# A change to a kernel

A Trainium2 kernel in Tile for eight cores. Each change is traced through the code before it is run; then its result is given, and at the end why.

## The inputs

From the reference program:

~~~python
D_MODEL = 1024
BATCH = 1
SEQ = 512
DEPTH = 1
CHUNK = 64
D_MIX = D_MODEL
D_LRU = D_MIX // 2
D_SGU = D_MIX - D_LRU
LRU_HEADS = 8
LRU_HEAD_DIM = D_LRU // LRU_HEADS
CONV_WIDTH = 4
LRU_C = 8.0
SGU_HEADS = 8
SGU_HEAD_DIM = D_SGU // SGU_HEADS
SGU_BLOCK = 128
N_GROUPS = 4
EXPERTS_PER_GROUP = 8
N_EXPERTS = N_GROUPS * EXPERTS_PER_GROUP
TOP_K = 2
D_EXPERT = D_MODEL // 2
MOE_BLOCK = 512
EPS = 1e-6
kernel_name = "hybrid_rglru_gmlp_hmoe_block"
_drawn_inputs = setup_float32
def setup_float32(seed: int = 0) -> dict:
    key = jax.random.key(0)
    ks = jax.random.split(key, 32)
    f32 = jnp.float32
    L = DEPTH
    nrm = lambda k, shape, scale: jax.random.normal(k, shape, f32) * scale
    gain = lambda k, shape: 1.0 + 0.01 * jax.random.normal(k, shape, f32)
    base = jax.random.uniform(ks[10], (L, D_LRU), f32, 0.9, 0.999) ** (1.0 / LRU_C)
    lru_lambda = jnp.log(base) - jnp.log1p(-base)
    return {
        "x": nrm(ks[0], (BATCH, SEQ, D_MODEL), 1.0),
        "c": nrm(ks[1], (BATCH, D_MODEL), 1.0),
        "ada_w": nrm(ks[2], (L, D_MODEL, 6 * D_MODEL), D_MODEL ** -0.5),
        "ada_b": nrm(ks[3], (L, 6 * D_MODEL), 0.01),
        "norm1_g": gain(ks[4], (L, D_MODEL)),
        "w_in": nrm(ks[5], (L, D_MODEL, 2 * D_MIX), D_MODEL ** -0.5),
        "conv_w": nrm(ks[6], (L, CONV_WIDTH, D_LRU), CONV_WIDTH ** -0.5),
        "conv_b": nrm(ks[7], (L, D_LRU), 0.01),
        "gate_a_w": nrm(ks[8], (L, LRU_HEADS, LRU_HEAD_DIM, LRU_HEAD_DIM), LRU_HEAD_DIM ** -0.5),
        "gate_a_b": nrm(ks[9], (L, D_LRU), 0.01),
        "gate_i_w": nrm(ks[11], (L, LRU_HEADS, LRU_HEAD_DIM, LRU_HEAD_DIM), LRU_HEAD_DIM ** -0.5),
        "gate_i_b": nrm(ks[12], (L, D_LRU), 0.01),
        "lru_lambda": lru_lambda,
        "sgu_ln_g": gain(ks[13], (L, D_SGU)),
        "sgu_ln_b": nrm(ks[14], (L, D_SGU), 0.01),
        "sgu_w": nrm(ks[15], (L, SGU_HEADS, SGU_BLOCK, SGU_BLOCK), SGU_BLOCK ** -0.5),
        "sgu_b": gain(ks[16], (L, SGU_HEADS, SGU_BLOCK)),
        "w_out": nrm(ks[17], (L, D_MIX, D_MODEL), D_MIX ** -0.5),
        "norm2_g": gain(ks[18], (L, D_MODEL)),
        "router_group_w": nrm(ks[19], (L, D_MODEL, N_GROUPS), D_MODEL ** -0.5),
        "router_group_b": nrm(ks[20], (L, N_GROUPS), 0.01),
        "router_expert_w": nrm(ks[21], (L, D_MODEL, N_EXPERTS), D_MODEL ** -0.5),
        "router_expert_b": nrm(ks[22], (L, N_EXPERTS), 0.01),
        "expert_w1": nrm(ks[23], (L, N_EXPERTS, D_MODEL, D_EXPERT), D_MODEL ** -0.5),
        "expert_w3": nrm(ks[24], (L, N_EXPERTS, D_MODEL, D_EXPERT), D_MODEL ** -0.5),
        "expert_w2": nrm(ks[25], (L, N_EXPERTS, D_EXPERT, D_MODEL), D_EXPERT ** -0.5),
        "final_g": gain(ks[26], (D_MODEL,)),
    }
def setup_float32(seed=0):
    import zlib
    import numpy as np
    out = dict(_drawn_inputs(seed))
    spreads = {}
    factors = {'norm1_g': 12.86,
     'conv_b': 28.624,
     'gate_a_b': 64.0,
     'gate_i_b': 195.792,
     'sgu_ln_g': 200.0,
     'sgu_ln_b': 200.0,
     'sgu_b': 64.0,
     'norm2_g': 35.219,
     'router_group_b': 29.417,
     'router_expert_b': 118.173,
     'final_g': 164.374}
    for name, (base, spread) in spreads.items():
        noise = np.random.default_rng([zlib.crc32(name.encode()), seed]).standard_normal(out[name].shape)
        drawn = base * np.exp(spread * noise) if base else spread * noise
        out[name] = __import__('jax').numpy.asarray(drawn.astype(out[name].dtype))
    for name, factor in factors.items():
        out[name] = (out[name] * factor).astype(out[name].dtype)
    return out
def setup_inputs():
    return {k: jnp.asarray(v).astype(jnp.bfloat16) for k, v in setup_float32(0).items()}
~~~

## The kernel

This version passes the check below. Parts that the changes do not touch are left out, as marked.

~~~python
import math
import concourse.bass as bass
from concourse import mybir
BF = mybir.dt.bfloat16
F32 = mybir.dt.float32
ACT = mybir.ActivationFunctionType
OP = mybir.AluOpType
AX = mybir.AxisListType
ENG = mybir.EngineType
EPS = 1e-6
CAP = 72
OFF = 128 - CAP
OV = 2 * CAP - 128
LIM = CAP
YG = 28
HG = 38
def input_shard_spec():
    ax = ("core_a", "core_b", "hbm")
    return {
        "expert_w1": (None, ax, None, None),
        "expert_w3": (None, ax, None, None),
        "expert_w2": (None, ax, None, None),
# ... lines 23 to 36 left out
def kernel(tc, ins, outs):
    nc = tc.nc
    ins = {k: v[tuple(slice(None) for _ in v.shape)] for k, v in ins.items()}
    V, S, G, T = nc.vector, nc.scalar, nc.gpsimd, nc.tensor
    with tc.sbuf_pool(name="sb", bufs=1) as pool, tc.psum_pool(name="ps", bufs=8) as pp:
        def sb(name, shape, dt=F32, tag=None):
            return pool.tile(shape, dt, name=name, tag=tag or name)
        def bank(name, dt=F32):
            return pp.tile([128, 512 if dt == F32 else 1024], dt, name=name, tag="bank")
        loads = []
        g2d = nc.dram_tensor("g2d", [3072], F32)
        g2d = g2d[:]
        def after(i, j):
            tc.add_manual_dep(i.ins, j.ins.name, mybir.DependencyInfo(mybir.DependencyClass.Sync, mybir.DependencyReason.DATA))
        def ld(out, in_, depth=None, eng=None):
            i = (eng or nc.sync).dma_start(out=out, in_=in_)
            if depth:
                if len(loads) >= depth:
                    after(i, loads[-depth])
                loads.append(i)
            return i
# ... lines 58 to 66 left out
        with tc.collective(replica_groups=[list(range(8))],
# ... lines 68 to 71 left out
            def send(i, dst, src, rep=None, rea=None, sizes=None):
                kw = dict(repeat=rep) if rep else dict(rearrange=rea)
                if sizes:
                    kw["sizes"] = sizes
                return cc.remote_dma_broadcast_einops(dst, src, remote_sem=cc.sems[i], **kw)
            def got(i, inc, dst):
                cc.wait_inc(cc.sems[i], inc, acquire=[dst])
# ... lines 79 to 91 left out
            lngb = sb("lngb", [128, 2, 64], BF)
            wr = sb("wr", [128, 8, 36], BF)
            rb = sb("rb", [64, 36], BF)
            def small():
                def l(out, in_):
                    ld(out, in_, eng=nc.gpsimd)
                l(vecs[0:48], ins["ada_b"][0].rearrange("(m p) -> m p", p=128))
                l(vecs[48:56], ins["norm1_g"][0].rearrange("(m p) -> m p", p=128))
                l(vecs[56:64], ins["norm2_g"][0].rearrange("(m p) -> m p", p=128))
            def l_sgub():
                ld(sgub[:], ins["sgu_b"][0], eng=nc.gpsimd)
            def small2():
                def l(out, in_):
                    ld(out, in_, eng=nc.gpsimd)
# ... lines 106 to 110 left out
                l(sguw[:], ins["sgu_w"][0, 0])
                l(lngb[:, 0], ins["sgu_ln_g"].broadcast_to([128, 64]))
                l(lngb[:, 1], ins["sgu_ln_b"].broadcast_to([128, 64]))
                l(wr[:, :, 0:4], ins["router_group_w"][0].rearrange("(k p) g -> p k g", p=128))
                l(wr[:, :, 4:36], ins["router_expert_w"][0].rearrange("(k p) g -> p k g", p=128))
                l(rb[:, 0:4], ins["router_group_b"].broadcast_to([64, 4]))
                l(rb[:, 4:36], ins["router_expert_b"].broadcast_to([64, 32]))
            win = sb("win", [128, 8, 4, 64], BF)
            wv = ins["w_in"][0].rearrange("(k p) (q c) -> p k q c", p=128, q=4)
            def winld(k, e, p):
                ld(win[:, k], wv[:, k, :, bass.ds(p * 64, 64)], eng=e)
# ... lines 122 to 124 left out
            D = 4
            for i in range(4):
                ld(ada[:, 2048 + 1024 * i:3072 + 1024 * i], ins["ada_w"][0][:, 2048 + 1024 * i:3072 + 1024 * i], D)
            wout = sb("wout", [128, 8, 1024], BF)
            for rr in range(4):
                for h in range(2):
                    wo = ins["w_out"][0, 512 * h:512 * h + 512].rearrange("(r c) d -> c r d", c=64)
                    ld(wout[64 * h:64 * h + 64, 2 * rr:2 * rr + 2], wo[:, 2 * rr:2 * rr + 2], D)
            w1, w3, w2 = {}, {}, {}
            def loadw(e, tag1, tag3, between=None):
                for dst, name, tag in ((w1, "w1", tag1), (w3, "w3", tag3)):
                    t = sb("%s_%d" % (name, e), [128, 8, 512], BF, tag=tag)
                    src = ins["expert_" + name][0, e].rearrange("(k p) f -> p k f", p=128)
                    for i in range(4):
                        if between and name == "w1" and i == 2:
                            between()
                        ld(t[:, 2 * i:2 * i + 2], src[:, 2 * i:2 * i + 2], D)
                    dst[e] = t
# ... lines 143 to 147 left out
            def warm(n, w=512):
                for i in range(n):
                    T.matmul(pw[:, 0:w], wz[:, 0:128], wz[:, 0:w], start=True, stop=True)
# ... lines 151 to 181 left out
            V.tensor_scalar(th[:], th[:], 1.0, None, OP.add)
            V.reciprocal(th[:], th[:])
            cond2 = sb("cond2", [128, 2], BF)
            V.tensor_mul(cond2[:, 0:1], th[:], ccol[:])
# ... lines 186 to 209 left out
            def turnx(nn, k, eng):
                pst = bank("pst", BF)
                for kk in range(2):
                    for n in range(2):
                        T.transpose(pst[:, 256 * kk + 128 * n:256 * kk + 128 * n + 128],
                                    xt[:, 2 * nn + n, 128 * (k + kk):128 * (k + kk) + 128], idb[:])
                eng(xT[:, k:k + 2, 256 * nn:256 * nn + 256], pst[:, 0:512].rearrange("p (a b) -> p a b", a=2))
            def ssqx(nn, n, eng):
                a = ssq[:, 2 * nn + n:2 * nn + n + 1]
                if eng is V:
                    V.scalar_tensor_tensor(wp2[:], xt[:, 2 * nn + n], 1.0, xt[:, 2 * nn + n], OP.mult, OP.mult, accum_out=a)
                else:
                    S.activation(junk[:], xt[:, 2 * nn + n], ACT.Square, accum_out=a)
            def rstdx(nn):
                r = rstd[:, 2 * nn:2 * nn + 2]
                S.activation(r, ssq[:, 2 * nn:2 * nn + 2], ACT.Ln, scale=1.0 / 1024, bias=cst[:, 0:1])
                S.activation(r, r, ACT.Exp, scale=-0.5)
# ... lines 227 to 246 left out
            def hi(k):
                if k < 3:
                    V.tensor_scalar(wp[:, 0, k], winf[:, k], sg1[:, k:k + 1], None, OP.mult)
                else:
                    S.activation(wp[:, 0, k], winf[:, k], ACT.Copy, scale=sg1[:, k:k + 1])
            def lo(k):
                V.scalar_tensor_tensor(wp[:, 1, k], winf[:, k], sg1[:, k:k + 1], wp[:, 0, k], OP.mult, OP.subtract)
            psuv = [bank("psuv0"), None]
            def uvmm(k, hf):
                for n in range(2):
                    for hl in range(2):
                        T.matmul(psuv[hf][:, 128 * n:128 * n + 128], xT[:, k, 256 * hf + 128 * n:256 * hf + 128 * n + 128], wp[:, hl, k, 128:256],
                                 start=(k == 0 and n == 0 and hl == 0), stop=(k == 7 and hl == 1), skip_group_check=True)
            psz = [bank("psz0"), None]
            def zmm(k, hf):
                for hl in range(2):
                    T.matmul(psz[hf][:, 0:256], wp[:, hl, k, 0:128], xT[:, k, 256 * hf:256 * hf + 256],
                             start=(k == 0 and hl == 0), stop=(k == 7 and hl == 1))
            psR = bank("psR")
            Rb = sb("Rb", [128, 512])
            def rmm(hf):
                for n in (2 * hf, 2 * hf + 1):
                    T.matmul(psR[:, 128 * n:128 * n + 128], rstd[:, n:n + 1].broadcast_to([128, 128]), idf[:], start=True, stop=True)
            hi(0)
            hi(1)
# ... lines 272 to 333 left out
            Y = sb("Y", [128, 8, 128], BF)
            Yv = Y[:].rearrange("p s (h t) -> p s h t", h=2)
            H = [slice(0, 256), slice(256, 512)]
            def conv(hf):
                c, o = H[hf], 256 * hf
                V.tensor_mul(q[:, 3 + o:259 + o], psz[hf][:, 0:256], Rb[:, c])
                S.activation(xc[:, c], q[0:64, 3 + o:259 + o], ACT.Identity, scale=ch[:, 3:4], bias=cbias[:])
            def conv2(hf):
                c, o = H[hf], 256 * hf
                for k in range(3):
                    V.scalar_tensor_tensor(xc[:, c], q[0:64, o + k:o + k + 256], ch[:, k:k + 1], xc[:, c], OP.mult, OP.add)
            def geluz(hf):
                c, o = H[hf], 256 * hf
                S.activation(gg[:, c], q[64:128, 3 + o:259 + o], ACT.Gelu_apprx_tanh, bias=bch[64:128, 0:1])
            psgt = [None, None]
            def gatemm(hf):
                c = H[hf]
                psgt[hf] = bank("psgate")
                T.matmul(psgt[hf][0:64, 0:256], gw[:, 0], xcb[:, c], start=True, stop=True)
                T.matmul(psgt[hf][0:64, 256:512], gw[:, 1], xcb[:, c], start=True, stop=True)
            def gatetanh(hf):
                c = H[hf]
                S.activation(tr[:, c], psgt[hf][0:64, 0:256], ACT.Tanh, scale=0.5, bias=hb[:, 0:1])
                S.activation(ti[:, c], psgt[hf][0:64, 256:512], ACT.Tanh, scale=0.5, bias=hb[:, 1:2])
            ys = sb("ys", [128, 2, 4, 128], BF)
            G.memset(ys[:, :, :, 0:64], 0.0)
            psuv[1] = bank("psuv1")
            psz[1] = bank("psz1")
            U, W = slice(0, 64), slice(64, 128)
            uv = sb("uv", [128, 4, 128])
            buv = sb("buv", [128, 128])
            def uvz(n):
                V.scalar_tensor_tensor(uv[:, n], psuv[n // 2][:, 128 * (n % 2):128 * (n % 2) + 128], rstd[:, n:n + 1], buv[:], OP.mult, OP.add)
            for k in range(3):
                uvmm(k, 1)
            T.matmul(psb2[:, 0:128], bch[:, 1:2].broadcast_to([128, 128]), idf[:], start=True, stop=True)
            conv(0)
            V.tensor_copy(buv[:], psb2[:, 0:128])
            uvz(0)
            uvz(1)
            conv2(0)
            G.tensor_copy(xcb[:, H[0]], xc[:, H[0]])
            S.preload_act_table_set("gelu_apprx_tanh_and_others")
            T.transpose(psv2[:, 128:256], sguw[:], idb[:])
            for k in range(3, 8):
                uvmm(k, 1)
            rmm(1)
            for k in range(8):
                zmm(k, 1)
                if k == 5:
                    gatemm(0)
            pidG = nc.gpsimd.partition_id()
            xTo = sb("xTo", [128, 8, 64], BF)
            G.tensor_copy(xTo[:], xT[:, :, bass.ds(pidG * 64, 64)])
            uvz(2)
            uvz(3)
            S.copy(Rb[:, H[1]], psR[:, H[1]])
            S.activation(uv[:, :, W], uv[:, :, W], ACT.Gelu_apprx_tanh)
            geluz(0)
            gatetanh(0)
            wsT = sb("wsT", [128, 128], BF)
            V.tensor_copy(wsT[:], psv2[:, 128:256])
            V.memset(wsT[64:128, 0:64], 0.0)
            stat = sb("stat", [128, 2, 4])
            vsq = sb("vsq", [128, 64])
            for n in range(4):
                V.scalar_tensor_tensor(vsq[:], uv[:, n, W], 1.0, uv[:, n, W], OP.mult, OP.mult, accum_out=stat[:, 1, n:n + 1])
            V.tensor_reduce(out=stat[:, 0], in_=uv[:, :, W], axis=AX.X, op=OP.add)
            incS = send(1, statA[:], stat[:].rearrange("p a b -> p (a b)"), rep="R p f -> S p R f")
            psrs = bank("psrs")
            T.matmul(psrs[:, 0:1], wsT[:], onesb[:, 0:1], start=True, stop=True)
            G.tensor_mul(ti[:, H[0]], ti[:, H[0]], xc[:, H[0]])
            G.tensor_add(ti[:, H[0]], ti[:, H[0]], xc[:, H[0]])
            conv(1)
            S.activation(uv[:, :, U], uv[:, :, U], ACT.Gelu_apprx_tanh)
            conv2(1)
            V.tensor_copy(xcb[:, H[1]], xc[:, H[1]])
            geluz(1)
            S.preload_act_table_set("exp_and_others")
            gatemm(1)
            rsum = sb("rsum", [128, 1])
            V.tensor_copy(rsum[:], psrs[:, 0:1])
            Bic = sb("Bic", [128, 64])
            V.tensor_scalar(Bic[:], lngb[:, 1], rsum[:], cv[:, 64:65], OP.mult, OP.add)
            lng = sb("lng", [128, 64])
            V.tensor_scalar(lng[:], lngb[:, 0], math.sqrt(512.0), None, OP.mult)
            ug = sb("ug", [128, 4, 64])
            ub = sb("ub", [128, 4, 64])
            G.tensor_mul(ug[:], uv[:, :, U], lng[:].unsqueeze(1).broadcast_to([128, 4, 64]))
            psmB = bank("psmB")
            for m in range(32):
                T.matmul(psmB[:, 2 * m:2 * m + 2], ada[:, 2048 + 128 * m:2048 + 128 * m + 128], cond2[:], start=True, stop=True)
            S.activation(av[:, H[0]], tr[:, H[0]], ACT.Exp, scale=hn[:], bias=hn[:])
            got(1, incS, statA[:])
            mom = sb("mom", [128, 2, 4])
            V.tensor_reduce(out=mom[:].rearrange("p a b -> p (a b)"), in_=statA[:].rearrange("p r f -> p f r"), axis=AX.X, op=OP.add)
            var = sb("var", [128, 4])
            V.tensor_mul(var[:], mom[:, 0], mom[:, 0])
            V.scalar_tensor_tensor(var[:], var[:], -1.0 / 512, mom[:, 1], OP.mult, OP.add)
            V.tensor_scalar(var[:], var[:], 0.0, 512 * EPS, OP.max, OP.add)
            G.tensor_tensor(var[:], var[:], mh[:], OP.pow)
            S.activation(mul[:, H[0]], av[:, H[0]], ACT.Square)
            V.tensor_scalar(mom[:, 0], mom[:, 0], 1.0 / 512, None, OP.mult)
            S.activation(tr[:, H[1]], psgt[1][0:64, 0:256], ACT.Tanh, scale=0.5, bias=hb[:, 0:1])
            S.activation(av[:, H[1]], tr[:, H[1]], ACT.Exp, scale=hn[:], bias=hn[:])
            S.activation(ti[:, H[1]], psgt[1][0:64, 256:512], ACT.Tanh, scale=0.5, bias=hb[:, 1:2])
            partB = sb("partB", [128, 32])
            V.tensor_reduce(out=partB[:], in_=psmB[:, 0:64].rearrange("p (m t) -> p m t", t=2), axis=AX.X, op=OP.add)
            incB = send(2, modB[:], partB[:], rep="R p f -> S p R f")
            S.preload_act_table_set("sqrt_and_others")
            G.tensor_mul(mul[:, H[1]], av[:, H[1]], av[:, H[1]])
            G.tensor_mul(ub[:], uv[:, :, U], Bic[:].unsqueeze(1).broadcast_to([128, 4, 64]))
            vh = sb("vh", [128, 4, 64])
            V.tensor_scalar(mul[:, H[0]], mul[:, H[0]], 1.0, None, OP.min)
            S.activation(mul[:, H[0]], mul[:, H[0]], ACT.Sqrt, scale=-0.25, bias=cst[0:64, 1:2])
            V.scalar_tensor_tensor(ti[:, H[1]], ti[:, H[1]], 1.0, xc[:, H[1]], OP.add, OP.mult)
            for n in range(4):
                if n == 2:
                    V.tensor_scalar(mul[:, H[1]], mul[:, H[1]], 1.0, None, OP.min)
                    S.activation(mul[:, H[1]], mul[:, H[1]], ACT.Sqrt, scale=-0.25, bias=cst[0:64, 1:2])
                V.tensor_scalar(vh[:, n], uv[:, n, W], mom[:, 0, n:n + 1], var[:, n:n + 1], OP.subtract, OP.mult)
            vhl = sb("vhl", [128, 2, 256], BF)
            vhf = vh[:].rearrange("p a b -> p (a b)")
            V.tensor_copy(vhl[:, 0], vhf)
            V.tensor_sub(vhl[:, 1], vhf, vhl[:, 0])
            pss = bank("pss")
            T.matmul(pss[:, 0:256], wsT[:], vhl[:, 0], start=True, stop=False)
            T.matmul(pss[:, 0:256], wsT[:], vhl[:, 1], start=False, stop=True)
            G.tensor_mul(mul[:, H[0]], mul[:, H[0]], ti[:, H[0]])
            V.tensor_mul(mul[:, H[1]], mul[:, H[1]], ti[:, H[1]])
            V.tensor_tensor_scan(hs[:, H[0]], av[:, H[0]], mul[:, H[0]], 0.0, OP.mult, OP.add)
            G.tensor_mul(gg[:, H[0]], hs[:, H[0]], gg[:, H[0]])
            V.tensor_mul(ug[:], ug[:], pss[:, 0:256].rearrange("p (a b) -> p a b", a=4))
            V.tensor_add(ug[:], ug[:], ub[:])
            V.tensor_copy(ys[:, 0, :, 64:128], ug[:])
            G.tensor_sub(ys[:, 1, :, 64:128], ug[:], ys[:, 0, :, 64:128])
            warm(16, 128)
            psy = [bank("psy", BF) for hl in range(2)]
            for hl in range(2):
                if hl:
                    warm(1)
                for n in range(4):
                    T.transpose(psy[hl][:, 128 * n:128 * n + 128], ys[:, hl, n], idb[:])
            V.tensor_tensor_scan(hs[:, H[1]], av[:, H[1]], mul[:, H[1]], hs[:, 255:256], OP.mult, OP.add)
            gv = [gg[:, H[hf]].rearrange("p (s t) -> p s t", s=4) for hf in range(2)]
            S.copy(Yv[0:64, 0:4, 0], gv[0])
            G.tensor_sub(Yv[0:64, 0:4, 1], gv[0], Yv[0:64, 0:4, 0])
            S.copy(Yv[64:128, :, 0], psy[0][64:128, 0:512].rearrange("p (s t) -> p s t", s=8))
            V.tensor_mul(gg[:, H[1]], hs[:, H[1]], gg[:, H[1]])
            S.copy(Yv[64:128, :, 1], psy[1][64:128, 0:512].rearrange("p (s t) -> p s t", s=8))
            V.tensor_copy(Yv[0:64, 4:8, 0], gv[1])
            iY = V.tensor_sub(Yv[0:64, 4:8, 1], gv[1], Yv[0:64, 4:8, 0])
            incY = send(3, Yall[:], Y[:], rea="R p S f -> S p R f")
            S.preload_act_table_set("natural_log_exp_and_others")
            got(2, incB, modB[:])
            mB = sb("mB", [128, 32])
            iB = V.tensor_reduce(out=mB[:], in_=modB[:].rearrange("p r f -> p f r"), axis=AX.X, op=OP.add)
            after(loads[YG], iB)
            V.tensor_add(mB[:], mB[:], cv[:, 16:48])
            sg2 = sb("sg2", [128, 8])
            V.scalar_tensor_tensor(sg2[:], mB[:, 16:24], 1.0, cv[:, 56:64], OP.add, OP.mult)
            mBh = sb("mBh", [128, 32, 2], BF)
            V.tensor_copy(mBh[:, :, 0], mB[:])
            V.tensor_sub(mBh[:, :, 1], mB[:], mBh[:, :, 0])
            warm(28, 128)
            got(3, incY, Yall[:])
            x2T = sb("x2T", [128, 8, 64], tag="av")
            tb = sb("tb", [128, 2, 8, 64], BF, tag="ti")
            sq = sb("sq", [128, 8, 64], BF)
            x2b = sb("x2b", [128, 2, 8, 64], BF, tag="Rb")
            h2 = [sb("h2_%d" % h, [64, 512], BF) for h in range(2)]
            psx = [bank("psx%d" % pc) for pc in range(4)]
            pslg = bank("pslg")
            psrb = bank("psrb")
            psh = bank("psh", BF)
            for pc in range(4):
                for m in (2 * pc, 2 * pc + 1):
                    for r in range(8):
                        for hl in range(2):
                            T.matmul(psx[pc][:, 64 * (m % 2):64 * (m % 2) + 64], wout[:, r, 128 * m:128 * m + 128],
                                     Yall[:, r, 64 * hl:64 * hl + 64], start=(r == 0 and hl == 0), stop=(r == 7 and hl == 1))
            for pc in range(5):
                ms = slice(2 * pc, 2 * pc + 2)
                if pc < 4:
                    for m in (2 * pc, 2 * pc + 1):
                        V.scalar_tensor_tensor(x2T[:, m], psx[pc][:, 64 * (m % 2):64 * (m % 2) + 64], mB[:, m:m + 1], xTo[:, m], OP.mult, OP.add)
                    for m in (2 * pc, 2 * pc + 1):
                        S.activation(tb[:, 0, m], x2T[:, m], ACT.Copy, scale=sg2[:, m:m + 1])
                    S.activation(sq[:, ms], x2T[:, ms], ACT.Square)
                if pc:
                    for m in (2 * pc - 2, 2 * pc - 1):
                        V.scalar_tensor_tensor(tb[:, 1, m], x2T[:, m], sg2[:, m:m + 1], tb[:, 0, m], OP.mult, OP.subtract)
                if pc < 4:
                    G.tensor_copy(x2b[:, 0, ms], x2T[:, ms])
                    G.tensor_sub(x2b[:, 1, ms], x2T[:, ms], x2b[:, 0, ms])
            for pc in range(4):
                for m in range(2 * pc, 2 * pc + 2):
                    T.matmul(pslg[0:64, 64:65], sq[:, m], onesb[:, 0:1], start=(m == 0), stop=(m == 7), skip_group_check=True)
                for m in range(2 * pc, 2 * pc + 2):
                    T.transpose(psh[0:64, 128 * m:128 * m + 128], tb[:, 0, m], idb[:])
                if pc == 2:
                    for k in range(8):
                        for hl in range(2):
                            T.matmul(psrb[0:64, 0:36], mBh[:, 8 + k, hl:hl + 1].broadcast_to([128, 64]), wr[:, k],
                                     start=(k == 0 and hl == 0), stop=(k == 7 and hl == 1))
                for k in range(2 * pc, 2 * pc + 2):
                    for hl in range(2):
                        T.matmul(pslg[0:64, 0:36], tb[:, hl, k], wr[:, k], start=False, stop=(k == 7 and hl == 1), skip_group_check=True)
            rbias = sb("rbias", [64, 36])
            V.tensor_add(rbias[:], psrb[0:64, 0:36], rb[:])
            rs2 = sb("rs2", [64, 1])
            S.activation(rs2[:], pslg[0:64, 64:65], ACT.Ln, scale=1.0 / 1024, bias=cst[0:64, 0:1])
            S.activation(rs2[:], rs2[:], ACT.Exp, scale=-0.5)
            lg = sb("lg", [64, 36])
            V.scalar_tensor_tensor(lg[:], pslg[0:64, 0:36], rs2[:], rbias[:], OP.mult, OP.add)
            iH = S.activation(h2[0][:], psh[0:64, 0:512], ACT.Copy, scale=rs2[:])
            incH = [None, None]
            incH[0] = send(4, h2a[0][:], h2[0][:], rep="R (j p) f -> S (R p) j f", sizes=dict(p=16))
            fg = sb("fg", [64, 1024], BF)
            lfg = []
            loadw(3, "xT", "xt", lambda: lfg.append(ld(fg[:], ins["final_g"].unsqueeze(0).broadcast_to([64, 1024]))))
            w2[2] = sb("w2_2", [128, 4, 1024], BF)
            w2[3] = sb("w2_3", [128, 4, 1024], BF)
            w2[0] = sb("w2_0", [128, 4, 1024], BF, tag="ada")
            w2[1] = sb("w2_1", [128, 4, 1024], BF, tag="wout")
            for c in (slice(0, 512), slice(512, 768), slice(768, 1024)):
                for e in (2, 3, 0, 1):
                    src = ins["expert_w2"][0, e].rearrange("(k p) f -> p k f", p=128)
                    for ks in (slice(0, 2), slice(2, 4)) if c.start == 0 else (slice(0, 4),):
                        ld(w2[e][:, ks, c], src[:, ks, c], D)
            psf = [bank("psf%d" % h) for h in range(3)]
            gm = sb("gm", [64, 1])
            V.tensor_reduce(out=gm[:], in_=lg[:, 0:4], axis=AX.X, op=OP.max)
            gsel = sb("gsel", [64, 4])
            iS = V.tensor_scalar(gsel[:], lg[:, 0:4], gm[:], 1.0, OP.is_ge, OP.subtract)
            ml = sb("ml", [64, 4, 8])
            V.scalar_tensor_tensor(ml[:], gsel[:].unsqueeze(2).broadcast_to([64, 4, 8]), 1e30,
                                   lg[:, 4:36].rearrange("p (g e) -> p g e", g=4), OP.mult, OP.add)
            mlf = ml[:].rearrange("p g e -> p (g e)")
            t8 = sb("t8", [64, 8])
            V.max(t8[:], mlf)
            nt1 = sb("nt1", [64, 1])
            V.tensor_scalar(nt1[:], t8[:, 0:1], -1.0, None, OP.mult)
            ex = sb("ex", [64, 32])
            S.activation(ex[:], mlf, ACT.Exp, bias=nt1[:])
            ngm = sb("ngm", [64, 1])
            V.tensor_scalar(ngm[:], gm[:], -1.0, None, OP.mult)
            eg = sb("eg", [64, 4])
            den = sb("den", [64, 1])
            S.activation(eg[:], lg[:, 0:4], ACT.Exp, bias=ngm[:], accum_out=den[:])
            e2 = sb("e2", [64, 1])
            V.scalar_tensor_tensor(ex[:], mlf, t8[:, 1:2], ex[:], OP.is_ge, OP.mult, accum_out=e2[:])
            V.tensor_mul(den[:], e2[:], den[:])
            V.reciprocal(den[:], den[:])
            Ws = sb("Ws", [64, 8, 4])
            iW = V.tensor_scalar(Ws[:], ex[:].rearrange("p (s e) -> p s e", s=8), den[:], None, OP.mult)
            incW = send(6, Wd[:], Ws[:], rea="R (j p) S f -> S (R p) j f", sizes=dict(p=16))
            S.activation(h2[1][:], psh[0:64, 512:1024], ACT.Copy, scale=rs2[:])
            incH[1] = send(5, h2a[1][:], h2[1][:], rep="R (j p) f -> S (R p) j f", sizes=dict(p=16))
            S.preload_act_table_set("silu_and_others")
            after(lfg[0], iS)
            after(loads[HG], iW)
            for m in range(8):
                for hl in range(2):
                    p, c = ((0, m), (0, m), (1, m - 4), (2, m - 6))[m // 2]
                    rows = slice(0, 32) if p == 2 else slice(0, 64)
                    T.matmul(psf[p][rows, 128 * c:128 * c + 128], x2b[:, hl, m, rows], idb[:], start=(c == 0 and hl == 0), stop=False, skip_group_check=True)
            warm(36, 128)
            got(6, incW, Wd[:])
            Mb = sb("Mb", [128, 4, 4], BF)
            V.tensor_scalar(Mb[:], Wd[:], 0.0, None, OP.is_gt)
            psp = bank("psp")
            Mf = Mb[:].rearrange("p j e -> p (j e)")
            T.matmul(psp[:, 0:16], trib[:], Mf, start=True, stop=False, skip_group_check=True)
            T.matmul(psp[:, 0:16], idm[:], Mf, start=False, stop=False, skip_group_check=True)
            for j in range(3):
                T.matmul(psp[:, 4 * j + 4:16].rearrange("p (a b) -> p a b", b=4), onesb[:],
                         Mb[:, j:j + 1].broadcast_to([128, 3 - j, 4]), start=False, stop=(j == 2), skip_group_check=True)
            for j in range(4):
                T.matmul(psp[:, 16:20], onesb[:], Mb[:, j], start=False, stop=(j == 3), skip_group_check=True)
            P = sb("P", [128, 4, 4, CAP], BF)
            for j in range(4):
                for es in (slice(0, 2), slice(2, 4)) if j == 0 else (slice(0, 4),):
                    n = es.stop - es.start
                    V.tensor_tensor(P[:, j, es], iot[:, es], psp[:, 4 * j + es.start:4 * j + es.stop].unsqueeze(2).broadcast_to([128, n, CAP]), OP.is_equal)
            msk = sb("msk", [128, 4, OV], BF)
            V.tensor_tensor(msk[:], iov[:], psp[:, 16:20].unsqueeze(2).broadcast_to([128, 4, OV]), OP.is_lt)
            cnt = sb("cnt", [128, 20])
            V.tensor_copy(cnt[:], psp[:, 0:20])
            lim = sb("lim", [128, 4])
            for e in range(2):
                V.tensor_scalar(lim[:, e::2], cnt[:, 17 - e:20:2], float(CAP), -1.0, OP.min, OP.mult)
            V.tensor_scalar(lim[:], lim[:], 128.0, float(LIM), OP.add, OP.min)
            kept = sb("kept", [128, 4, 4])
            V.scalar_tensor_tensor(kept[:], cnt[:, 0:16].rearrange("p (j e) -> p j e", j=4), 256.0, lim[:].unsqueeze(1).broadcast_to([128, 4, 4]), OP.add, OP.is_lt)
            Wm = sb("Wm", [128, 4, 4])
            V.tensor_mul(Wm[:], Wd[:], kept[:])
            over = sb("over", [128, 4])
            V.tensor_sub(over[:], cnt[:, 16:20], lim[:])
            nrf = sb("nrf", [1, 1])
            rtab = sb("rtab", [1, 4, 8])
            V.scalar_tensor_tensor(rtab[:], over[0:1].unsqueeze(2).broadcast_to([1, 4, 8]), 1.0, io8[:].unsqueeze(1).broadcast_to([1, 4, 8]), OP.mult, OP.is_gt, accum_out=nrf[:])
            nri = sb("nri", [1, 1], mybir.dt.int32)
            V.tensor_copy(nri[:], nrf[:])
            Pw = sb("Pw", [128, 4, 2, 128], BF, tag="win")
            Po = sb("Po", [128, 4, 2, OV], BF)
            for j in range(4):
                Pv = P[:, j].rearrange("p (a b) c -> p a b c", b=2)
                Wv = Wm[:, j].rearrange("p (a b) -> p a b", b=2)
                G.tensor_mul(Pw[:, j, :, 0:CAP], Pv[:, :, 0], Wv[:, :, 0:1].broadcast_to([128, 2, CAP]))
                G.tensor_mul(Pw[:, j, :, CAP:128], Pv[:, :, 1, OV:CAP], Wv[:, :, 1:2].broadcast_to([128, 2, CAP - OV]))
                G.tensor_mul(Po[:, j], Pv[:, :, 1, 0:OV], Wv[:, :, 1:2].broadcast_to([128, 2, OV]))
                G.tensor_add(Pw[:, j, :, OFF:CAP], Pw[:, j, :, OFF:CAP], Po[:, j])
            def win_(e):
                o = 128 * (e // 2) + OFF * (e % 2)
                return slice(o, o + CAP)
            XT = sb("XT", [128, 8, 256], BF, tag="wp")
            def gath(k, j, psg, es=range(4)):
                for e in es:
                    T.matmul(psg[:, win_(e)], h2a[k // 4][:, j, 128 * (k % 4):128 * (k % 4) + 128], P[:, j, e],
                             start=(j == 0 and e == 0), stop=(j == 3), skip_group_check=True)
            def gout(k, psg):
                if k % 2:
                    V.tensor_scalar(XT[:, k], psg[:, 0:256], mB[:, 8 + k:9 + k], None, OP.add)
                else:
                    S.activation(XT[:, k], psg[:, 0:256], ACT.Identity, bias=mB[:, 8 + k:9 + k])
            got(4, incH[0], h2a[0][:])
            pg = [bank("psg") for k in range(4)]
            for es in (range(2), range(2, 4)):
                for k in range(4):
                    gath(k, 0, pg[k], es)
            for j in range(1, 4):
                for k in range(4):
                    gath(k, j, pg[k])
            for k in range(4):
                gout(k, pg[k])
            got(5, incH[1], h2a[1][:])
            for k in range(4, 8):
                psg = bank("psg")
                for j in range(4):
                    gath(k, j, psg)
                gout(k, psg)
            at = [sb("at%d" % e, [128, 4, CAP], BF) for e in range(4)]
            for e in range(4):
                if e == 2:
                    nr = nc.values_load(nri[0:1, 0:1], engines=(ENG.DVE, ENG.PE, ENG.Activation, ENG.Pool, ENG.SP), min_val=0, max_val=32)
                ps1 = bank("ps1")
                ps3 = bank("ps3")
                for w, ps in ((w1, ps1), (w3, ps3)):
                    for ks in ((range(7), (7,)) if e == 0 and ps is ps1 else (range(8),)):
                        for fc in range(4):
                            for k in ks:
                                T.matmul(ps[:, CAP * fc:CAP * fc + CAP], w[e][:, k, 128 * fc:128 * fc + 128], XT[:, k, win_(e)],
                                         start=(k == 0 and fc == 0), stop=(k == 7), skip_group_check=True)
                if e == 0:
                    PT = sb("PT", [128, 2, 512], BF, tag="gg")
                    for s in range(2):
                        psT = bank("psT", BF)
                        for j in range(4):
                            T.transpose(psT[:, 128 * j:128 * j + 128], Pw[:, j, s], idb[:])
                        S.copy(PT[:, s], psT[:, 0:512])
                sl = sb("sl%d" % (e % 2), [128, 4, CAP], tag="xc" if e % 2 else "q")
                S.activation(sl[:].rearrange("p a b -> p (a b)"), ps1[:, 0:4 * CAP], ACT.Silu)
                ov = slice(OFF, CAP) if e % 2 == 0 else slice(0, OV)
                V.tensor_mul(sl[:, :, ov], sl[:, :, ov], msk[:, e].unsqueeze(1).broadcast_to([128, 4, OV]))
                V.tensor_mul(at[e][:].rearrange("p a b -> p (a b)"), sl[:].rearrange("p a b -> p (a b)"), ps3[:, 0:4 * CAP])
            Yov = sb("Yov", [128, 4, 1024], BF, tag="w3_0")
            for j in range(4):
                G.memset(Yov[:, j], 0.0)
            with tc.If(nr > 0):
                cum = sb("cum", [1, 4])
                V.tensor_reduce(out=cum[:], in_=rtab[:], axis=AX.X, op=OP.add)
                for e in range(3):
                    V.tensor_add(cum[:, e + 1:e + 2], cum[:, e + 1:e + 2], cum[:, e:e + 1])
                ef = sb("ef", [1, 32, 4])
                G.iota(ef[:], pattern=[[1, 32], [0, 4]], base=0, channel_multiplier=0, allow_small_or_imprecise_dtypes=True)
                V.tensor_tensor(ef[:], cum[:].unsqueeze(1).broadcast_to([1, 32, 4]), ef[:], OP.is_le)
                er = sb("er", [1, 32])
                V.tensor_reduce(out=er[:], in_=ef[:], axis=AX.X, op=OP.add)
                ei = sb("ei", [1, 32], mybir.dt.int32)
                V.tensor_copy(ei[:], er[:])
                posx = sb("posx", [128, 4, 4])
                io64 = sb("io64", [128, 64], tag="iov")
                G.iota(io64[:], pattern=[[1, 64]], base=0, channel_multiplier=0, allow_small_or_imprecise_dtypes=True)
                V.tensor_scalar(posx[:], Wd[:], 0.0, 1e6 + 256, OP.is_gt, OP.mult)
                V.tensor_add(posx[:], posx[:], cnt[:, 0:16].rearrange("p (j e) -> p j e", j=4))
                V.tensor_sub(posx[:], posx[:], lim[:].unsqueeze(1).broadcast_to([128, 4, 4]))
                V.tensor_scalar(posx[:], posx[:], 1e6, None, OP.subtract)
                nc.sync.dma_start(out=g2d.rearrange("(m p) -> p m", p=128), in_=mB[:, 8:32])
                g2f = sb("g2f", [64, 2048], tag="w3_1")
                nc.sync.dma_start(out=g2f[:, 0:1024], in_=g2d[0:1024].unsqueeze(0).broadcast_to([64, 1024]))
                nc.sync.dma_start(out=g2f[:, 1024:2048], in_=g2d[2048:3072].unsqueeze(0).broadcast_to([64, 1024]))
                fA = sb("fA", [128, 2048], BF, tag="xt")
                fB = sb("fB", [64, 4096], BF, tag="w1_1")
                wf = [sb("wf%d" % i, [128, 4096], BF, tag=t) for i, t in enumerate(("w1_2", "w3_2", "xT"))]
                XTf = fA[:, 0:512].rearrange("p (k c) -> p k c", k=8)
                Pf = fA[:, 512:768].rearrange("p (j c) -> p j c", j=4)
                Pwf = fA[:, 768:1024].rearrange("p (j c) -> p j c", j=4)
                atf = fA[:, 1024:1280]
                PTf, af, yef, Xf = fB[:, 0:512], fB[:, 512:1024], fB[:, 1024:2048], fB[:, 2048:3072]
                pf1, pf3 = (bank("fb%d" % i) for i in range(2))
                pt = bank("fbt", BF)
                slf = sb("slf", [64, 512], tag="q")
                with tc.For_i(0, nr, 1) as i:
                    e = nc.values_load(ei[0:1, bass.ds(i, 1)], engines=(ENG.DVE, ENG.SP), min_val=0, max_val=3)
                    pe = posx[:, :, bass.ds(e, 1)]
                    for n, t in (("w1", wf[0]), ("w3", wf[1]), ("w2", wf[2])):
                        nc.sync.dma_start(out=t[:].rearrange("p (k f) -> p k f", k=4 if n == "w2" else 8),
                                          in_=ins["expert_" + n][0, bass.ds(e, 1)].rearrange("o (k p) f -> p (o k) f", p=128))
                    V.tensor_tensor(Pf, io64[:].unsqueeze(1).broadcast_to([128, 4, 64]), pe.broadcast_to([128, 4, 64]), OP.is_equal)
                    V.tensor_tensor(Pwf, Pf, Wd[:, :, bass.ds(e, 1)].broadcast_to([128, 4, 64]), OP.mult)
                    V.tensor_scalar(pe, pe, 64.0, None, OP.subtract)
                    for h, ps in ((0, pf1), (1, pf3)):
# ... lines 747 to 777 left out
            GR = [(0, 0, 0, 4), (1, 0, 4, 2), (1, 1, 6, 2)]
            def down(ms):
                ps2 = [bank("ps2") for m in ms]
                for es in ((0, 1, 2), (3,)):
                    for m, ps in zip(ms, ps2):
                        for e in es:
                            for fc in range(4):
                                T.matmul(ps[:, win_(e)], w2[e][:, fc, 128 * m:128 * m + 128], at[e][:, fc],
                                         start=(e == 0 and fc == 0), stop=(fc == 3), skip_group_check=True)
                for m, ps in zip(ms, ps2):
                    if m in (1, 3):
                        V.tensor_scalar(yT[:, m], ps[:, 0:256], mB[:, 24 + m:25 + m], None, OP.mult)
                    else:
                        S.activation(yT[:, m], ps[:, 0:256], ACT.Copy, scale=mB[:, 24 + m:25 + m])
            def turn(g):
                _, _, m0, nm = GR[g]
                for s in range(2):
                    pst2 = bank("pst2", BF)
                    for m in range(nm):
                        T.transpose(pst2[:, 128 * m:128 * m + 128], yT[:, m0 + m, 128 * s:128 * s + 128], idb[:])
                    (V.tensor_copy if s % 2 else S.copy)(ye[:, s, 128 * m0:128 * (m0 + nm)], pst2[:, 0:128 * nm])
            sent = {}
            def sendR(sem, g, js):
                h, x, _, _ = GR[g]
                sent[sem] = (send(sem, Yr[h][:, x, js], Yp[h][:, x, js], rea="R (S p) j f -> S (R p) j f", sizes=dict(p=16)), Yr[h][:, x, js])
            def sums(sem, p, rows, js):
                inc, dst = sent[sem]
                if js[0] == 0:
                    got(sem, inc, dst)
                w, nw = rows.stop - rows.start, 512 if p == 0 else 256
                for j in js:
                    T.matmul(psf[p][rows, 0:nw], selw[:, 48 - 16 * (j - js[0]):48 - 16 * (j - js[0]) + w], dst[:, j], start=False, stop=(j == js[-1]), skip_group_check=True)
            def comb(g, js):
                h, x, m0, nm = GR[g]
                c = slice(128 * m0, 128 * (m0 + nm))
                for j in js:
                    psc = bank("psc")
                    act = g == 2 and j % 2 == 0
                    for s in range(2):
                        T.matmul(psc[:, 0:128 * nm], PT[:, s, 128 * j:128 * j + 128], ye[:, s, c], start=(s == 0), stop=(s == 1 and not act))
                    if act:
                        T.matmul(psc[:, 0:128 * nm], idb[:], Yov[:, j, c], start=False, stop=True)
                        S.copy(Yp[h][:, x, j], psc[:, 0:128 * nm])
                    else:
                        V.tensor_add(Yp[h][:, x, j], psc[:, 0:128 * nm], Yov[:, j, c])
                    if g != 1 and j % 2:
                        sendR(((7, 13), None, (11, 12))[g][j // 2], g, slice(j - 1, j + 1))
                if g == 1 and js[-1] == 3:
                    sendR(8, 1, slice(0, 4))
            down((0, 1))
            down((2,))
# ... lines 829 to 838 left out
            comb(1, (0, 1))
            R2 = [slice(0, 32), slice(32, 64)]
            psf.append(bank("psf3"))
            for m in (6, 7):
                for hl in range(2):
                    T.matmul(psf[3][32:64, 128 * m - 768:128 * m - 640], x2b[:, hl, m, 32:64], idb[:], start=(m == 6 and hl == 0), stop=False, skip_group_check=True)
            turn(2)
            comb(1, (2, 3))
# ... lines 847 to 887 left out
~~~

## The check

Each version is built for the chip and then run in the instruction-level simulator with its race detector on. The run must end, and the outputs must be finite and agree with the reference within bounds. A version can fail by a data race, a semaphore race, a deadlock, NaN or inf, wrong values, a read of memory that it has not written, or a refusal by the build. The simulator fills memory that was never written with NaN and refuses most reads of bytes that still belong to an earlier tile. Tile gives a tile its slot at its first write; tiles of one tag take their slots in the order in which the code first writes them, while other ready work may be reordered; a deadlock over slots is found when the kernel is built. The race detector takes semaphore waits and drains, with what follows from them, as order. Queue order serves between TensorE's matmuls and transposes, except in the row-tile case below; on another engine it does not order a compute instruction's write after an earlier compute instruction's read, whatever the distance. It also counts as data races, when nothing orders them, two engines on one PSUM bank and 32-partition quadrant, reads included; two matmuls from different row tiles of one tiling mode into one bank and quadrant; and two Pool instructions in which different Q7 cores both read or both write the same 16 partitions, the cores being counted from each operand's start partition. A wait on an engine's compute instruction covers its earlier compute instructions. Most reads of SBUF or PSUM bytes last written under another tensor's name are refused, padding included.

## Change 1, to the kernel above

~~~diff
--- before.py
+++ after.py
@@ -496,6 +496,13 @@
             V.tensor_copy(mBh[:, :, 0], mB[:])
             V.tensor_sub(mBh[:, :, 1], mB[:], mBh[:, :, 0])
             warm(28, 128)
+            psrb = bank("psrb")
+            for k in range(8):
+                for hl in range(2):
+                    T.matmul(psrb[0:64, 0:36], mBh[:, 8 + k, hl:hl + 1].broadcast_to([128, 64]), wr[:, k],
+                             start=(k == 0 and hl == 0), stop=(k == 7 and hl == 1))
+            rbias = sb("rbias", [64, 36])
+            V.tensor_add(rbias[:], psrb[0:64, 0:36], rb[:])
             got(3, incY, Yall[:])
             x2T = sb("x2T", [128, 8, 64], tag="av")
             tb = sb("tb", [128, 2, 8, 64], BF, tag="ti")
@@ -504,43 +511,37 @@
             h2 = [sb("h2_%d" % h, [64, 512], BF) for h in range(2)]
             psx = [bank("psx%d" % pc) for pc in range(4)]
             pslg = bank("pslg")
-            psrb = bank("psrb")
             psh = bank("psh", BF)
+            MG = [range(0, 2), range(2, 4), range(4, 7), range(7, 8)]
             for pc in range(4):
-                for m in (2 * pc, 2 * pc + 1):
+                for m in MG[pc]:
                     for r in range(8):
                         for hl in range(2):
-                            T.matmul(psx[pc][:, 64 * (m % 2):64 * (m % 2) + 64], wout[:, r, 128 * m:128 * m + 128],
+                            T.matmul(psx[pc][:, 64 * (m - MG[pc][0]):64 * (m - MG[pc][0]) + 64], wout[:, r, 128 * m:128 * m + 128],
                                      Yall[:, r, 64 * hl:64 * hl + 64], start=(r == 0 and hl == 0), stop=(r == 7 and hl == 1))
             for pc in range(5):
-                ms = slice(2 * pc, 2 * pc + 2)
                 if pc < 4:
-                    for m in (2 * pc, 2 * pc + 1):
-                        V.scalar_tensor_tensor(x2T[:, m], psx[pc][:, 64 * (m % 2):64 * (m % 2) + 64], mB[:, m:m + 1], xTo[:, m], OP.mult, OP.add)
-                    for m in (2 * pc, 2 * pc + 1):
+                    mg = MG[pc]
+                    ms = slice(mg[0], mg[-1] + 1)
+                    for m in mg:
+                        V.scalar_tensor_tensor(x2T[:, m], psx[pc][:, 64 * (m - mg[0]):64 * (m - mg[0]) + 64], mB[:, m:m + 1], xTo[:, m], OP.mult, OP.add)
+                    for m in mg:
                         S.activation(tb[:, 0, m], x2T[:, m], ACT.Copy, scale=sg2[:, m:m + 1])
                     S.activation(sq[:, ms], x2T[:, ms], ACT.Square)
                 if pc:
-                    for m in (2 * pc - 2, 2 * pc - 1):
+                    for m in MG[pc - 1]:
                         V.scalar_tensor_tensor(tb[:, 1, m], x2T[:, m], sg2[:, m:m + 1], tb[:, 0, m], OP.mult, OP.subtract)
                 if pc < 4:
                     G.tensor_copy(x2b[:, 0, ms], x2T[:, ms])
                     G.tensor_sub(x2b[:, 1, ms], x2T[:, ms], x2b[:, 0, ms])
             for pc in range(4):
-                for m in range(2 * pc, 2 * pc + 2):
+                for m in MG[pc]:
                     T.matmul(pslg[0:64, 64:65], sq[:, m], onesb[:, 0:1], start=(m == 0), stop=(m == 7), skip_group_check=True)
-                for m in range(2 * pc, 2 * pc + 2):
+                for m in MG[pc]:
                     T.transpose(psh[0:64, 128 * m:128 * m + 128], tb[:, 0, m], idb[:])
-                if pc == 2:
-                    for k in range(8):
-                        for hl in range(2):
-                            T.matmul(psrb[0:64, 0:36], mBh[:, 8 + k, hl:hl + 1].broadcast_to([128, 64]), wr[:, k],
-                                     start=(k == 0 and hl == 0), stop=(k == 7 and hl == 1))
-                for k in range(2 * pc, 2 * pc + 2):
+                for k in MG[pc]:
                     for hl in range(2):
                         T.matmul(pslg[0:64, 0:36], tb[:, hl, k], wr[:, k], start=False, stop=(k == 7 and hl == 1), skip_group_check=True)
-            rbias = sb("rbias", [64, 36])
-            V.tensor_add(rbias[:], psrb[0:64, 0:36], rb[:])
             rs2 = sb("rs2", [64, 1])
             S.activation(rs2[:], pslg[0:64, 64:65], ACT.Ln, scale=1.0 / 1024, bias=cst[0:64, 0:1])
             S.activation(rs2[:], rs2[:], ACT.Exp, scale=-0.5)
@@ -583,10 +584,10 @@
             S.activation(eg[:], lg[:, 0:4], ACT.Exp, bias=ngm[:], accum_out=den[:])
             e2 = sb("e2", [64, 1])
             V.scalar_tensor_tensor(ex[:], mlf, t8[:, 1:2], ex[:], OP.is_ge, OP.mult, accum_out=e2[:])
-            V.tensor_mul(den[:], e2[:], den[:])
+            V.reciprocal(e2[:], e2[:])
             V.reciprocal(den[:], den[:])
             Ws = sb("Ws", [64, 8, 4])
-            iW = V.tensor_scalar(Ws[:], ex[:].rearrange("p (s e) -> p s e", s=8), den[:], None, OP.mult)
+            iW = V.tensor_scalar(Ws[:], ex[:].rearrange("p (s e) -> p s e", s=8), e2[:], den[:], OP.mult, OP.mult)
             incW = send(6, Wd[:], Ws[:], rea="R (j p) S f -> S (R p) j f", sizes=dict(p=16))
             S.activation(h2[1][:], psh[0:64, 512:1024], ACT.Copy, scale=rs2[:])
             incH[1] = send(5, h2a[1][:], h2[1][:], rep="R (j p) f -> S (R p) j f", sizes=dict(p=16))
~~~

### Trace

1. The diff in order.
 - Hunk 1: `psrb`, its 16 matmuls, `rbias` and its `V.tensor_add` move to between `warm(28, 128)` and `got(3, incY, Yall[:])`. This touches one `bank` slot, `mBh`, `wr`, `rb` and `rbias`.
 - Hunk 2a: the old `psrb = bank(...)` goes and `MG` is added. The four `psx` banks now hold 2, 2, 3 and 1 column blocks.
 - Hunk 2b: the `x2T`, `tb`, `sq` and `x2b` loop runs over `MG`, with `ms` moved inside `if pc < 4`.
 - Hunk 2c: the `pslg` and `psh` loop runs over `MG`, and the old `psrb` block and `rbias` add are removed.
 - Hunk 3: the product `e2*den` becomes a reciprocal of `e2`, and `Ws` takes two pointer scalars.

2. Does the early `psrb` have its operands? `mBh[:, :, 0]` and `mBh[:, :, 1]` are written by `V.tensor_copy(mBh[:, :, 0], mB[:])` and `V.tensor_sub(mBh[:, :, 1], ...)`, a few lines above the new matmuls. The indices `8 + k` run 8, 12, 15 for k = 0, 4, 7, inside 32. `wr` columns 0:4 and 4:36 and `rb` columns 0:4 and 4:36 are all loaded in the printed lines of `small2`. Whether `small2` is called before this point is a left-out line, but `lngb`, filled in the same function, is already read by `Bic`, well above the new place. So the 16 matmuls read only bytes written under those names, and Tile makes them wait for the loads.

3. Does the accumulation in `psrb` still come out? k = 0, hl = 0 has `start=True`, the other 15 accumulate, and k = 7, hl = 1 stops. The group occupies its own bank, columns 0:36, partitions 0 to 63. Its neighbours on TensorE are `warm`, which writes `pw`, and the `psx` matmuls, which write other banks. All contract over 128 rows, so queue order serves here.

4. Can the `bank` tag, with `bufs=8`, lock up? The first-write order was `psx0..3, pslg, psrb, psh`; it is now `psrb, psx0..3, pslg, psh`. With `pw`, written by later `warm` calls, the set counts 1 + 7 = 8, as before.
 The new first write of `psrb` may have to wait for an older bank, such as `pss`, `psmB` or `psy`. Their readers are `V.tensor_mul(ug[:], ug[:], pss...)`, the `partB` reduction and the two `S.copy(Yv[64:128...` lines. None of these depends on `psrb` or on anything written after it.
 `psrb` itself is freed by the `rbias` add, which needs only the 16 matmuls and `rb`. The later `psf` banks therefore find `psrb` and the `psx` banks released by readers that precede them. No cycle appears.

5. Does moving vector and PE work ahead of `got(3, ...)` make cores wait on each other? The moved work depends on `got(2, incB, modB[:])`. Every core issues `send(2, ...)` from `partB` and `send(3, ...)` from `Y` above this place, and neither depends on `psrb`. The semaphore numbers and increments are untouched. `send(4)`, `send(5)` and `send(6)` still derive from data after `got(3)`, so the remote order is kept.

6. Do the new groups fit and land where they are read?
 - pc = 0: m = 0, 1, columns 0:64 and 64:128.
 - pc = 2: m = 4, 5, 6, columns 0:64, 64:128, 128:192, of 512 available.
 - pc = 3: m = 7, columns 0:64.
 The reader uses the same `64 * (m - mg[0])`. At pc = 2, m = 5 begins with `start=True` in the bank that already holds m = 4. The Trainium skill's PSUM page says such a start clears the written bits over the bank, not the data, and the group of m = 4 had finished all 16 matmuls. The sum for m = 4 stays, and the same holds for m = 6.

7. Could VectorE read block m = 4 while TensorE still writes m = 6 of that bank? The `scalar_tensor_tensor` lines come after all the `psx` matmuls in the code, and Tile serialises two engines on one bank within a tensor. The read of m = 4 thus waits for the last matmul of `psx[2]`, while `psx[3]` is another bank. This closes without a collision.

8. Coverage and the trailing trip. `ms` is 0:2, 2:4, 4:7, 7:8, so `sq`, `x2T` and both halves of `x2b` have all eight columns written once. Trip pc = 4 skips the blocks using `mg` and `ms`, and handles `MG[3]`, m = 7, for `tb[:, 1]`. At pc = 3 it handles m = 4, 5, 6. Each `tb[:, 1, m]` follows the `S.activation` that wrote `tb[:, 0, m]`, and Tile tracks that dependence. The GpSimd pair `tensor_copy` and `tensor_sub` starts at partition 0 in every operand, so the Q7 cores keep their own 16 partitions.

9. Does `pslg` survive regrouping? m = 0 starts on column 64 and clears the bank's bits in partitions 0 to 63. The logits in columns 0:36 come with `start=False`: k = 0, hl = 0 finds cleared bits and overwrites, and later ones add. Column 64 gets m = 1 through 7 without a second start. At the third trip m = 4, 5, 6 go first to column 64, then to `psh` at 512 to 896, then k = 4, 5, 6. The last trip stops both sums with m = 7 and k = 7. `psh` is another bank, 1024 bf16 columns, filled once each. The removed `psrb` block took no wait that these lines needed; their own tile dependences remain.

10. Is `rbias` ready and sized? It is `[64, 36]` under its own tag, written by the moved add and read later by the `lg` line. No other printed tile uses that tag, and only one operand of the add is in PSUM.

11. Is the new weight arithmetic legal and equal? `e2` comes from the accumulator of the `ex` line and contains exp(0) = 1 for the top expert, so it is at least 1. `den` sums four exponentials including exp(0), so it is at least 1. The reciprocals are finite. `ex * (1/e2) * (1/den)` equals the former `ex / (e2*den)` up to fp32 rounding. The selection is unchanged, since `ex` and `t8` are untouched. The two pointer scalars are both `[64, 1]` fp32; the skill's VectorE page requires one shared dtype, which holds. Consecutive vector writes and reads of `e2` and `den`, in place included, are not ordered by the pipeline flush alone, but Tile emits the semaphores for them. The ScalarE accumulator write of `den` precedes its reciprocal through the same tracking.

12. Forecast. The riskiest new access is the VectorE read of `psx[2]` with three blocks in one bank. It closes because each block's group is complete before the next start, and the bank dependence holds the read until the last matmul. The slot order of step 4 is the second risk, and it closes because every older bank but `pw`, which is in the count of 8, has a reader independent of `psrb`. No fault remains, so a pass is expected.

Verdict before the run: it passes the check (chance of passing: 92 in 100).

### Result

The version passed the check.

## Why change 1 passed

A near version was refused by the build:

~~~text
AssertionError: tensor_scalar on nc.gpsimd: op0=divide and op1=divide must each be one of bypass, add, subtract, mult, max, min, is_equal, is_gt, is_ge, is_le, is_lt, the Pool engine's TENSOR_SCALAR op set (neuron-cc: NCC_IXCG966 "Instruction engine check failed (Pool)"; a bit-vector op pair is a Vector-engine-only form there, NCC_IBIR766). not_equal and the bit-vector ops run on nc.vector.tensor_scalar; divide, pow, mod and abs_max on neither engine's tensor_scalar
~~~

From that version to this one:

~~~diff
--- before.py
+++ after.py
@@ -585,6 +585,8 @@
             e2 = sb("e2", [64, 1])
             V.scalar_tensor_tensor(ex[:], mlf, t8[:, 1:2], ex[:], OP.is_ge, OP.mult, accum_out=e2[:])
+            V.reciprocal(e2[:], e2[:])
+            V.reciprocal(den[:], den[:])
             Ws = sb("Ws", [64, 8, 4])
-            iW = G.tensor_scalar(Ws[:], ex[:].rearrange("p (s e) -> p s e", s=8), e2[:], den[:], OP.divide, OP.divide)
+            iW = V.tensor_scalar(Ws[:], ex[:].rearrange("p (s e) -> p s e", s=8), e2[:], den[:], OP.mult, OP.mult)
             incW = send(6, Wd[:], Ws[:], rea="R (j p) S f -> S (R p) j f", sizes=dict(p=16))
             S.activation(h2[1][:], psh[0:64, 512:1024], ACT.Copy, scale=rs2[:])
~~~

The place where it could most easily have broken is the new two-scalar `Ws` line. The near version wrote it as `G.tensor_scalar(..., e2[:], den[:], OP.divide, OP.divide)` and the build refused it. The message gives the rule: the Pool engine's `tensor_scalar` takes only a short list of ops, and divide is legal on neither engine's `tensor_scalar`. Moving the line to VectorE alone would therefore not have satisfied that rule (not run). This version forms `V.reciprocal(e2[:], e2[:])` and `V.reciprocal(den[:], den[:])`, then multiplies with `OP.mult, OP.mult` on `V`. Both scalars are `[64, 1]` fp32, so they share a dtype as the VectorE skill page asks, and each sum holds an exp(0) term, so neither is below about 1.

The other real risk is packing three blocks into `psx[2]`. Each block finishes its 16 matmuls before the next `start=True`, which by the PSUM skill page clears bits and not data. The reader's `64 * (m - mg[0])` matches the writer's, and the blocks reach column 192 of 512. The early `psrb` reads `mBh`, `wr` and `rb`, with both halves of `mBh` written just above it.

On a chip. No chip run of this version is shown, and a pass in the simulator leaves that open.

The trace in hindsight. Step 11 decided the changed arithmetic, with steps 6 and 7 for the packed bank. Step 4 is false in "The first-write order was `psx0..3, pslg, psrb, psh`": that is the order of the `bank()` calls. The old `psrb` matmuls stood under `if pc == 2`, after the first transpose into `psh` at pc = 0, so the first-write order was `psx0..3, pslg, psh, psrb`. Its count of 8 with `pw` rests on a left-out line, since the allocation of `pw` is not printed. Step 2 rested partly on the unseen call of `small2`. The pass settles the slot-deadlock doubt for this build and the load of `wr` and `rb` before use.

To carry over. When a weight is regrouped into one `tensor_scalar` with two pointer scalars, check that both ops are in the chosen engine's op set and that the scalars share a dtype. When a bank's first use moves, take the old slot order from the first writes, not from the `bank()` calls.
